# A change to a kernel

A Trainium2 kernel in raw Bass. Each change is traced through the code before it is run; then its result is given, and at the end why.

## The inputs

From the reference program:

~~~python
D_MODEL = 1024
BATCH = 1
SEQ = 512
DEPTH = 1
DEC_BATCH = 8
DEC_SEQ = 4
PAST_LEN = 2048
PAGE_SIZE = 128
POOL_WINDOWS = (2, 4, 8, 16)
N_POOL_GROUPS = len(POOL_WINDOWS)
POOL_GROUP = D_MODEL // 8
POOL_WIDTH = N_POOL_GROUPS * POOL_GROUP
POOL_BUF = max(POOL_WINDOWS) - 1
N_HEADS = 8
N_KV_HEADS = 2
HEAD_DIM = 64
GROUP = N_HEADS // N_KV_HEADS
Q_WIDTH = N_HEADS * HEAD_DIM
KV_WIDTH = N_KV_HEADS * HEAD_DIM
WINDOW = 128
ROPE_THETA = 10000.0
N_BRANCH = 2
IN_WIDTH = POOL_WIDTH + Q_WIDTH + 2 * KV_WIDTH + N_BRANCH * D_MODEL
D_FF = ((8 * D_MODEL // 3 + 127) // 128) * 128
ALPHA = (2.0 * DEPTH) ** 0.25
BETA = (8.0 * DEPTH) ** -0.25
LN_EPS = 1e-5
NEG_INF = -1e30
kernel_name = "hybrid_pool_swa_macaron_deepnorm_step"
_drawn_inputs = setup_inputs
def setup_inputs(seed: int = 0) -> dict:
    key = jax.random.key(seed)
    ks = jax.random.split(key, 32)
    f32 = jnp.float32
    wb = min(WINDOW, PAST_LEN)
    def nrm(k, shape, scale):
        return jax.random.normal(k, shape, f32) * scale
    L = DEPTH
    return {
        "x_prompt": nrm(ks[0], (BATCH, SEQ, D_MODEL), 1.0),
        "x_sample": nrm(ks[1], (DEC_BATCH, DEC_SEQ, D_MODEL), 1.0),
        "cache_pool_u": nrm(ks[2], (L, DEC_BATCH, POOL_BUF, POOL_WIDTH), 1.0),
        "cache_k_win": nrm(ks[3], (L, DEC_BATCH, wb, N_KV_HEADS, HEAD_DIM), 1.0),
        "cache_v_win": nrm(ks[4], (L, DEC_BATCH, wb, N_KV_HEADS, HEAD_DIM), 1.0),
        "w_in": nrm(ks[5], (L, D_MODEL, IN_WIDTH), D_MODEL ** -0.5),
        "pool_w_grp": nrm(ks[6], (L, N_POOL_GROUPS, POOL_GROUP, POOL_GROUP), POOL_GROUP ** -0.5),
        "pool_scale": 1.0 + nrm(ks[7], (L, POOL_WIDTH), 0.1),
        "attn_sinks": nrm(ks[8], (L, N_HEADS), 0.5),
        "w_pool_out": nrm(ks[9], (L, POOL_WIDTH, D_MODEL), POOL_WIDTH ** -0.5),
        "w_attn_out": nrm(ks[10], (L, Q_WIDTH, D_MODEL), Q_WIDTH ** -0.5),
        "w_out": nrm(ks[11], (L, D_MODEL, D_MODEL), BETA * D_MODEL ** -0.5),
        "ffn1_w1": nrm(ks[12], (L, D_MODEL, D_FF), D_MODEL ** -0.5),
        "ffn1_w3": nrm(ks[13], (L, D_MODEL, D_FF), D_MODEL ** -0.5),
        "ffn1_w2": nrm(ks[14], (L, D_FF, D_MODEL), BETA * D_FF ** -0.5),
        "ffn2_w1": nrm(ks[15], (L, D_MODEL, D_FF), D_MODEL ** -0.5),
        "ffn2_w3": nrm(ks[16], (L, D_MODEL, D_FF), D_MODEL ** -0.5),
        "ffn2_w2": nrm(ks[17], (L, D_FF, D_MODEL), BETA * D_FF ** -0.5),
        "ln1_g": 1.0 + nrm(ks[18], (L, D_MODEL), 0.02),
        "ln1_b": nrm(ks[19], (L, D_MODEL), 0.02),
        "ln2_g": 1.0 + nrm(ks[20], (L, D_MODEL), 0.02),
        "ln2_b": nrm(ks[21], (L, D_MODEL), 0.02),
        "ln3_g": 1.0 + nrm(ks[22], (L, D_MODEL), 0.02),
        "ln3_b": nrm(ks[23], (L, D_MODEL), 0.02),
    }
def setup_inputs(seed=0):
    import zlib
    import numpy as np
    out = dict(_drawn_inputs(seed))
    spreads = {}
    factors = {'attn_sinks': 48.981,
     'ln1_g': 2.865,
     'ln1_b': 2.783,
     'ln2_g': 7.78,
     'ln2_b': 16.409,
     'ln3_g': 22.589,
     'ln3_b': 23.235}
    for name, (base, spread) in spreads.items():
        noise = np.random.default_rng([zlib.crc32(name.encode()), seed]).standard_normal(out[name].shape)
        drawn = base * np.exp(spread * noise) if base else spread * noise
        out[name] = __import__('jax').numpy.asarray(drawn.astype(out[name].dtype))
    for name, factor in factors.items():
        out[name] = (out[name] * factor).astype(out[name].dtype)
    return out
~~~

## The kernel

This version passes the check below. Parts that the changes do not touch are left out, as marked.

~~~python
from contextlib import ExitStack
import numpy as np
import concourse.bass as bass
from concourse import mybir
P = 128
D = 1024
KD = D // P
SEQ = 512
DB, DS = 8, 4
NS = DB * DS
T = SEQ + NS
C = T // 2
PAST = 2048
FF = 2816
KF = FF // P // 2
POOLW = 512
WINDOWS = (2, 4, 8, 16)
NG = len(WINDOWS)
BUF = 15
SEG = BUF + DS
LINE = BUF + SEQ + DB * SEG
H, KV, HD = 8, 2, 64
GQ = H // KV
WIN = 128
NBLK = SEQ // WIN
CTXK = DB * WIN
SKEYS = CTXK + NS
QOFF, KOFF = POOLW, POOLW + H * HD
VOFF, GOFF = KOFF + KV * HD, KOFF + 2 * KV * HD
ALPHA = 2.0 ** 0.25
EPS = 1e-5
# ... lines 32 to 38 stand in the diff
FFN_UNITS = 2 * (UP + DOWN)
MIX_BASE = FFN_UNITS
WO_BASE = MIX_BASE + MIX1
# ... lines 42 to 44 left out
F32R = mybir.dt.float32r
ALU = mybir.AluOpType
ACT = mybir.ActivationFunctionType
# ... lines 48 to 56 stand in the diff
READS |= {f"S{n}": 4 for n in range(NBLK)} | {f"T{n}": 4 for n in range(1, NBLK)} | {f"PV{n}": 1 for n in range(NBLK)}
def freed(name):
    return sum(READS[r] for r in ROUNDS[:ROUNDS.index(name) + 1])
# ... lines 60 to 63 left out
def program(nc, a, out):
    ctx = ExitStack()
    with ctx:
        def sb(name, shape, dt=F32, where=None):
            return (where or ctx).enter_context(nc.sbuf_tensor(name, shape, dt))
        def sem(name):
            return ctx.enter_context(nc.semaphore(name))
        act_hi = sb("act_hi", [P, KD, T], F32R)
        act_lo = sb("act_lo", [P, KD, T], F32R)
        y = sb("y", [P, KD, T])
# ... lines 74 to 87 stand in the diff
        fsum = sb("fsum", [P, 2, C])
        rstd = sb("rstd", [P, C])
        p0 = sb("p0", [P, KD * C])
        tmp_a = sb("tmp_a", [P, 2, C])
        tmp_v = sb("tmp_v", [P, 2, C])
        tmp_r = sb("tmp_r", [P, C])
        sq = p0[:, :].rearrange("p (o t) -> p o t", o=KD)
        MAX, NEG_MAX, SINK, SUM, DEN, REC = range(6)
        with ExitStack() as ffn_mem:
# ... lines 97 to 111 stand in the diff
                p1 = sb("p1", [P, H * 2 * WIN], F32, branch_mem)
                with ExitStack() as line_mem:
# ... lines 114 to 124 stand in the diff
            m_lo = sb("m_lo", [P, KD, T], F32R, mix_mem)
        kctx = [m1[:, i, 0:4 * WIN].rearrange("p (b n) -> p b n", n=P) for i in range(2)]
        rows_k = p0[:, 2 * POOLW:2 * POOLW + 2 * P].rearrange("p (a n) -> p a n", a=2)
        uctx = p1[:, 0:POOLW]
        rows_u = p0[:, 0:2 * POOLW].rearrange("p (a n) -> p a n", a=2)
        psum = ctx.enter_context(nc.psum_tensor("psum", [P, 8, 512], F32))
        ident_in = sem("ident_in")
# ... lines 132 to 137 stand in the diff
        mm_done = [sem(f"mm_done{c}") for c in range(2)]
        evac = [sem(f"evac{c}") for c in range(2)]
        hid_hi_done = [sem(f"hid_hi_done{c}") for c in range(2)]
# ... lines 141 to 152 left out
        act_ready = [sem(f"act_ready{c}") for c in range(2)]
        turn_done = sem("turn_done")
        turn_read = sem("turn_read")
# ... lines 156 to 162 stand in the diff
        m_done = [sem(f"m_done{c}") for c in range(2)]
        att_mm = sem("att_mm")
# ... lines 165 to 189 left out
        def _(sp):
            def w_tiles(w, k0, kn):
                return w[0, k0 * P:(k0 + kn) * P, :].rearrange("(k p) n -> p k n", p=P)
            def load(slot, src, kn, cols):
                first = kn // 2 if kn <= KD else KD
                sp.dma_start(raw[:, slot, 0:first, :], src[:, 0:first, cols]).then_inc(raw_in[slot], 16)
# ... lines 196 to 229 stand in the diff
                raw_free(u)
                o = (m - (U_GB if m >= U_GB else U_GA)) // 2
                if m < U_Q:
                    load(slot, win_k, KD, slice(first_cols[m], first_cols[m] + P))
                elif m < U_GA:
                    for kv in range(KV):
                        c0 = QOFF + kv * GQ * HD + (m - U_Q) * HD
                        sp.dma_start(raw[:, slot, :, kv * HD:(kv + 1) * HD],
                                     win_k[:, :, c0:c0 + HD]).then_inc(raw_in[slot], 16)
                elif (m - U_GA) % 2 == 0:
                    c0 = GOFF + (m >= U_GB) * D + o * P
# ... lines 241 to 252 left out
            for i, (t0, n, _) in enumerate(TOK_TILES):
                sp.wait_ge(yout_done, 2 * i + 2)
                dst = out["y_prompt"][0, t0:t0 + n, :] if t0 < SEQ else out["y_sample"].rearrange("b t d -> (b t) d")
                sp.dma_start(dst, xin[0:n, i, :]).then_inc(stored, 16)
            sp.wait_ge(stored, 16 * len(TOK_TILES))
# ... lines 258 to 272 stand in the diff
            def feature_sum(l, c):
                for o in range(1, KD):
# ... lines 275 to 282 left out
                    ins = pool.tensor_tensor(fsum[:, c, :], first, y[:, o, tok(c)], ALU.add)
                    ins.then_inc(fsum_step if o < KD - 1 else fsum_done[c], 1)
            feature_sum(0, 0)
            feature_sum(0, 1)
            pool.wait_ge(mm_done[0], FFN_UNITS)
            pool.wait_ge(mm_done[1], FFN_UNITS)
            pool.memset(line[:, :, 0:BUF], 0.0).then_inc(win_step, 1)
            pool.dma_start(uctx[0:DB * BUF, :], a["cache_pool_u"][0].rearrange("b t w -> (b t) w")) \
                .then_inc(mixer_in, 16)
            for i in range(2):
# ... lines 293 to 320 stand in the diff
                    src = dst
            pool.wait_ge(att_free, freed("uout"))
            pool.dma_start(out["pool_u_prompt"][0, 0], rows_u[0:BUF, 0, :]).then_inc(side_stored, 16)
# ... lines 324 to 326 left out
            pool.wait_ge(att_free, freed("vkout"))
# ... lines 328 to 337 left out
        def _(act):
            def split(u, kn, at=None):
                s, r = (u if at is None else at) % SLOTS, (u if at is None else at) % RAWS
                act.wait_ge(raw_in[r], u * (32 // RAWS) + (32 - r * (32 // RAWS)))
                if at is not None or u >= SLOTS:
                    act.wait_ge(mm_done[1], u - (SLOTS - 1))
                n = min(kn, KD)
                ins = act.activation(ring_hi[:, s, 0:n, :], raw[:, r, 0:n, :], ACT.Copy)
                if kn > KD:
                    ins = act.activation(ext_hi[:, s, :, :], ext_raw[:, r, :, :], ACT.Copy)
                ins.then_inc(hi_done, 1)
# ... lines 349 to 353 left out
            def norm_affine(l, c):
# ... lines 355 to 357 left out
                for o in range(KD):
                    act.wait_ge(norm_done, 4 * l + 2 * c + o // 4 + 1)
                    act.activation(y[:, o, tok(c)], y[:, o, tok(c)], ACT.Identity, bias=ln_gb[:, 2 * l + 1, o:o + 1],
                                   scale=ln_gb[:, 2 * l, o:o + 1]).then_inc(aff_done, 1)
            def through(u, c, func, at=None, scale=1.0):
                act.wait_ge(mm_done[c], u + 1)
                act.wait_ge(evac[c], u)
                act.activation(tmp_a[:, c, :], psum[:, bank_of(u if at is None else at, c), 0:C], func, scale=scale) \
                    .then_inc(evac[c], 1)
# ... lines 367 to 370 left out
            def ffn(l, base, y_n):
                for half in range(2):
# ... lines 373 to 386 left out
                    with act.Fori(0, 4) as i:
                        for j in range(4):
                            up_step(2 + j, i * 4 + (b + 2 + j), KD)
                    for s in range(18, UP + LAG):
                        up_step(s, b + s, unit_kind(b + s + 2))
                    b += UP
                    for s in range(DOWN + LAG):
                        if s < DOWN:
                            residual(b + s, 0, y_n + s, 0.5)
                        if s >= LAG:
                            residual(b + s - LAG, 1, y_n + s - LAG, 0.5)
                            if b + s + 2 < UNITS:
                                split(b + s + 2, unit_kind(b + s + 2))
                        if half == 1 and s == DOWN - 1:
                            norm_squares(l, 0)
# ... lines 402 to 416 stand in the diff
                u = MIX_BASE + m
                bank = bank_of(u, c)
                if m < U_V:
# ... lines 420 to 430 stand in the diff
                    act.wait_ge(evac[c], u)
                    act.activation(vT[:, tok(c)], psum[:, bank, 0:C], ACT.Copy).then_inc(evac[c], 1)
                elif m >= U_GA and (m - U_GA) % 2 == 0:
                    through(u, c, ACT.Sigmoid)
            def copy_out(dst, src):
                act.activation(dst, src, ACT.Copy).then_inc(att_free, 1)
# ... lines 437 to 462 left out
            def exps(i):
                act.wait_ge(neg_done, i + 1)
                st = soft[:, i % 2]
                if i == NBLK:
                    parts = [(p0[:, kv * SKEYS:(kv + 1) * SKEYS], kv) for kv in range(KV)]
                else:
                    pb = (p0, p1)[i % 2][:, 0:H * 2 * WIN].rearrange("p (h k) -> p h k", h=H)
                    parts = [(pb[:, h, (WIN if i == 0 else 0):2 * WIN], h) for h in range(H)]
                for part, h in parts:
                    act.activation(part, part, ACT.Exp, bias=st[:, NEG_MAX, h:h + 1], accum_out=st[:, SUM, h:h + 1])
                act.activation(st[:, SINK, 0:len(parts)], st[:, SINK, 0:len(parts)], ACT.Exp).then_inc(exp_done, 1)
            for s in range(MIX1 + LAG):
# ... lines 475 to 478 left out
                if s >= LAG:
                    epilogue(s - LAG, 1)
                    split(MIX_BASE + s + 2, unit_kind(MIX_BASE + s + 2))
# ... lines 482 to 489 stand in the diff
                if s >= LAG:
                    residual(WO_BASE + s - LAG, 1, y_before(1) + s - LAG, 1.0)
                    split(WO_BASE + s + 2, unit_kind(WO_BASE + s + 2))
# ... lines 493 to 497 left out
            ffn(2, FFN2_BASE, 3 * DOWN)
            norm_squares(2, 1)
# ... lines 500 to 506 stand in the diff
        @block.vector
        def _(dve):
            steps = [0]
            def step(ins):
                ins.then_inc(v_step, 1)
                steps[0] += 1
                dve.wait_ge(v_step, steps[0])
            def split(u, kn, at=None):
                s, r = (u if at is None else at) % SLOTS, (u if at is None else at) % RAWS
                dve.wait_ge(hi_done, u + 1)
                n = min(kn, KD)
                ins = dve.tensor_tensor(ring_lo[:, s, 0:n, :], raw[:, r, 0:n, :], ring_hi[:, s, 0:n, :], ALU.subtract)
                if kn > KD:
                    ins = dve.tensor_tensor(ext_lo[:, s, :, :], ext_raw[:, r, :, :], ext_hi[:, s, :, :], ALU.subtract)
                ins.then_inc(lo_done, 1)
            def hidden(u, c, n, f, at):
                dve.wait_ge(mm_done[c], u + 1)
                dve.wait_ge(evac[c], u)
                if not isinstance(n, int) or n:
                    dve.wait_ge(hid_done[c], n)
                dve.tensor_tensor(tmp_v[:, c, :], psum[:, bank_of(at, c), 0:C], tmp_a[:, c, :], ALU.mult) \
                    .then_inc(evac[c], 1)
                dve.wait_ge(evac[c], u + 1)
# ... lines 530 to 534 left out
                dve.tensor_tensor(lo, v, hi, ALU.subtract).then_inc(hid_done[c], 1)
            def residual(u, c, o, factor):
                dve.wait_ge(evac[c], u + 1)
# ... lines 538 to 558 left out
            def split_act(l, c):
                for i in range(KD // 2):
# ... lines 561 to 564 left out
                    dve.tensor_tensor(act_lo[:, 2 * i:2 * i + 2, tok(c)], v, hi, ALU.subtract).then_inc(act_ready[c], 1)
            def ffn(l, base, hid_n):
                for half in range(2):
# ... lines 568 to 587 left out
                    for s in range(DOWN + LAG):
                        if s < DOWN:
                            residual(b + s, 0, s, 1.0 if half else ALPHA)
                        if s >= LAG:
                            residual(b + s - LAG, 1, s - LAG, 1.0 if half else ALPHA)
                            if b + s + 2 < UNITS:
                                split(b + s + 2, unit_kind(b + s + 2))
                        if half == 1 and s == DOWN - 1:
                            norm_center(l, 0)
# ... lines 597 to 609 stand in the diff
                dve.wait_ge(mm_done[c], u + 1)
                dve.wait_ge(evac[c], u)
                dve.wait_ge(evac[1 - c], u - LAG if c == 0 else u + LAG + 1)
                x = psum[:, bank_of(u, c), 0:C]
                step(dve.tensor_tensor(tmp_v[:, c, :], x, cos_sin[:, 0, tok(c)], ALU.mult))
                half = HD // 2
                for q in range(0, P, half):
                    to = q + half if q % HD == 0 else q - half
                    ins = dve.tensor_tensor(tmp_r[to:to + half, :], x[q:q + half, :],
                                            cos_sin[q:q + half, 1, tok(c)], ALU.mult)
                step(ins)
                dve.tensor_tensor(dst, tmp_v[:, c, :], tmp_r[:, :], ALU.add).then_inc(evac[c], 1)
            def epilogue(m, c):
# ... lines 623 to 625 left out
                elif U_Q <= m < U_GA:
                    rotate(u, c, qT[:, m - U_Q, tok(c)])
                    if m == U_GA - 1 and c == 1:
                        dve.wait_ge(evac[1], u + 1)
                        dve.tensor_copy(q_new[:, :].rearrange("p (j t) -> p j t", j=GQ), qT[:, :, SEQ:T]) \
                            .then_inc(q_new_done, 1)
                elif m >= U_GA and (m - U_GA) % 2 == 1:
                    dve.wait_ge(mm_done[c], u + 1)
                    dve.wait_ge(evac[c], u)
                    prod = psum[:, bank_of(u, c), 0:C]
                    if m < U_GB:
                        dve.tensor_tensor(m1[:, (m - U_GA) // 2, tok(c)], prod, tmp_a[:, c, :], ALU.mult) \
                            .then_inc(evac[c], 1)
# ... lines 639 to 642 left out
                    dve.tensor_tensor(tmp_v[:, c, :], prod, tmp_a[:, c, :], ALU.mult).then_inc(evac[c], 1)
                    dve.wait_ge(evac[c], u + 1)
                    step(dve.tensor_tensor(tmp_v[:, c, :], tmp_v[:, c, :], m1[:, o, tok(c)], ALU.add))
                    step(dve.tensor_copy(m_hi[:, o, tok(c)], tmp_v[:, c, :]))
                    dve.tensor_tensor(m_lo[:, o, tok(c)], tmp_v[:, c, :], m_hi[:, o, tok(c)], ALU.subtract) \
# ... lines 648 to 666 stand in the diff
                for i in range(2):
                    g = 2 * (name == "grp1") + i
                    for c in range(2):
                        v = rstd[:, :]
# ... lines 671 to 678 left out
            def scores(name):
                dve.wait_ge(att_mm, written(name))
                if name in ("Sa", "Sb"):
                    i, kv = NBLK, "ab".index(name[1])
                    if kv == 0:
                        dve.wait_ge(att_mm, written("T2"))
# ... lines 685 to 711 left out
            def divide(i):
                dve.wait_ge(exp_done, i + 1)
                st = soft[:, i % 2]
                if i == NBLK:
                    pb, hn = p0[:, 0:KV * SKEYS].rearrange("p (h k) -> p h k", h=KV), KV
                else:
                    k0 = WIN if i == 0 else 0
                    pb = (p0, p1)[i % 2][:, 0:H * 2 * WIN].rearrange("p (h k) -> p h k", h=H)[:, :, k0:2 * WIN]
                    hn = H
                step(dve.tensor_tensor(st[:, DEN, 0:hn], st[:, SUM, 0:hn], st[:, SINK, 0:hn], ALU.add))
                step(dve.reciprocal(st[:, REC, 0:hn], st[:, DEN, 0:hn]))
                for h in range(hn):
                    ins = dve.tensor_scalar(pb[:, h, :], pb[:, h, :], st[:, REC, h:h + 1], None, ALU.mult)
                ins.then_inc(prob_done, 1)
            def attended(name):
                dve.wait_ge(att_mm, written(name))
                if name == "PVs":
                    t0, n = SEQ, NS
                else:
                    t0, n = int(name[2]) * WIN, WIN
# ... lines 732 to 735 left out
            for s in range(MIX1 + LAG):
# ... lines 737 to 743 left out
                for name in STAGES.get(s, []):
                    if name == "uout":
                        pooled()
                    elif name in ("grp0", "grp1"):
                        grouped(name)
                    elif name[0] == "S":
# ... lines 750 to 758 stand in the diff
                if s >= LAG:
                    residual(WO_BASE + s - LAG, 1, s - LAG, ALPHA)
                    split(WO_BASE + s + 2, unit_kind(WO_BASE + s + 2))
# ... lines 762 to 770 left out
        def _(pe):
# ... lines 772 to 775 left out
            def part(u, c, kn, x_hi, x_lo, at=None, ready=None):
                s = (u if at is None else at) % SLOTS
                banks = 2 if MIX_BASE <= (u if at is None else at) < FFN2_BASE else 4
                bank = bank_of(u if at is None else at, c)
                pe.wait_ge(lo_done, u + 1)
                if at is not None or u >= banks:
                    pe.wait_ge(evac[c], u - (banks - 1))
                for k in range(kn):
# ... lines 784 to 788 left out
                    ins = pe.matmul(o, weights(s, k, False), x_hi[:, k, tok(c)], start=False, stop=k == kn - 1)
                ins.then_inc(mm_done[c], 1)
            def act_wait(l, c):
                return lambda k: pe.wait_ge(act_ready[c], (KD // 2) * l + k // 2 + 1) if k % 2 == 0 else None
            def mean(l, c):
                pe.wait_ge(fsum_done[c], l + 1)
                pe.wait_ge(consts_in, 16 * CONST_DMAS)
                pe.wait_ge(evac[1], (FFN_UNITS - LAG if c == 0 else FFN_UNITS) if l == 0 else 0) if l == 0 else None
                pe.matmul(psum[:, stat_bank(l, c), 0:C], mean_w[:, 0:P], fsum[:, c, :], start=True, stop=True) \
                    .then_inc(mean_done[c], 1)
            def variance(l, c):
                pe.wait_ge(sqsum_done, 2 * l + c + 1)
                pe.matmul(psum[:, stat_bank(l, c), 0:C], mean_w[:, 0:P], sq[:, 0, :], start=True, stop=True) \
                    .then_inc(var_done, 1)
            def ffn(l, base, act_l, hid_n):
                for half in range(2):
                    b = base + half * (UP + DOWN)
                    fresh = half == 0
                    def up(s, u, c):
                        ready = act_wait(act_l, c) if isinstance(u, int) and u == base else None
                        part(u, c, KD, act_hi, act_lo, at=s, ready=ready)
# ... lines 810 to 816 stand in the diff
                        up_static(s, 0)
                        up_static(s - LAG, 1)
                    with pe.Fori(0, 4) as i:
                        for j in range(4):
                            s = LAG + 4 + j
                            part(i * 4 + (b + s), 0, KD, act_hi, act_lo, at=b + s)
                            part(i * 4 + (b + s - LAG), 1, KD, act_hi, act_lo, at=b + s - LAG)
                    for s in range(UP, UP + LAG):
                        up_static(s - LAG, 1)
                    b += UP
                    def hid_wait(c):
                        return lambda k: pe.wait_ge(hid_done[c], hid_n + k + 1)
                    for s in range(DOWN + LAG):
                        if s < DOWN:
                            part(b + s, 0, KF, hid_hi, hid_lo, ready=hid_wait(0) if s == 0 else None)
                        if s >= LAG:
                            part(b + s - LAG, 1, KF, hid_hi, hid_lo, ready=hid_wait(1) if s == LAG else None)
                        if half == 1 and s == DOWN - 1:
                            mean(l, 0)
                        if half == 1 and s == DOWN:
# ... lines 837 to 848 stand in the diff
                pe.wait_ge(aff_done, KD * (4 + c + 1))
                if c == 0:
                    pe.wait_ge(evac[0], UNITS)
                if i >= 3:
                    pe.wait_ge(yout_done, 2 * (i - 3) + 2)
                for o in range(KD):
                    ins = pe.transpose(psum[0:n, out_bank(i) + o // 4, (o % 4) * P:(o % 4 + 1) * P],
# ... lines 856 to 871 stand in the diff
                elif name == "kctx":
                    for b in range(DB):
                        ins = pe.transpose(psum[:, 5 + b // 4, (b % 4) * P:(b % 4 + 1) * P], kctx[b // 4][:, b % 4, :],
                                           ident[:, :])
                elif name == "uout":
                    for c in range(2):
                        pe.wait_ge(evac[c], MIX_BASE + NG)
                    for g in range(NG):
                        pe.transpose(psum[0:BUF, 4, g * P:(g + 1) * P], line[:, g, SEQ:SEQ + BUF], ident[:, :])
                        ins = pe.transpose(psum[0:NS, 5, g * P:(g + 1) * P], u_new[:, g, :], ident[:, :])
                elif name == "vkout":
                    for c in range(2):
                        pe.wait_ge(evac[c], MIX_BASE + U_K + 1)
                    for n in range(NBLK):
                        pe.transpose(psum[:, 4, n * P:(n + 1) * P], vT[:, n * WIN:(n + 1) * WIN], ident[:, :])
                    pe.transpose(psum[0:NS, 5, 0:P], vT[:, SEQ:T], ident[:, :])
                    pe.transpose(psum[:, 6, 0:P], kT[:, SEQ - WIN:SEQ], ident[:, :])
# ... lines 889 to 896 stand in the diff
                        n = SEQ - C
                        seg = z[:, BUF + SEQ:LINE].rearrange("p (b s) -> p b s", s=SEG)[:, :, BUF:SEG]
                        pe.matmul(psum[:, 4 + 2 * i, 0:C], w, z[:, BUF:BUF + C], start=True, stop=True)
                        pe.matmul(psum[:, 5 + 2 * i, 0:n], w, z[:, BUF + C:BUF + SEQ], start=True, stop=True)
                        ins = pe.matmul(psum[:, 5 + 2 * i, n:C], w, seg, start=True, stop=True)
                elif name in ("Sa", "Sb"):
# ... lines 903 to 908 left out
                    ins = pe.matmul(psum[:, 6, 0:NS], q, kT[h, SEQ:T], start=True, stop=True)
                elif name[0] == "S":
                    n = int(name[1])
# ... lines 912 to 917 stand in the diff
                        h = slice(kv * HD, (kv + 1) * HD)
                        for j in range(GQ):
                            at = (j % 2) * 2 * WIN
                            ins = pe.matmul(psum[:, 4 + 2 * kv + j // 2, at + k0:at + 2 * WIN],
                                            qT[h, j, n * WIN:(n + 1) * WIN], kT[h, keys], start=True, stop=True)
                elif name in ("Ta", "Tb"):
# ... lines 924 to 929 left out
                    ins = pe.transpose(psum[0:NS, 6, 0:P], pk[:, CTXK:SKEYS], ident[:, :])
                elif name[0] == "T":
# ... lines 932 to 934 left out
                    for kt in range(1 if n == 0 else 0, 2):
                        for h in range(H):
                            ins = pe.transpose(psum[:, 4 + 2 * kt + h // GQ, (h % GQ) * P:(h % GQ + 1) * P],
# ... lines 938 to 956 left out
            def mix_part(m, c):
# ... lines 958 to 960 left out
                elif m < U_GB:
                    if m == U_GA + 1:
                        pe.wait_ge(poolz_done, 2 * NG)
                    part(u, c, NG, pz_hi, pz_lo)
                else:
                    if m == U_GB + 1:
                        pe.wait_ge(att_free, freed("PVs" if c else "PV2"))
# ... lines 968 to 989 left out
            ffn(2, FFN2_BASE, 2, 2 * KF)
            for i, (t0, n, c) in enumerate(TOK_TILES):
# ... lines 992 to 1003 stand in the diff
    freqs = f(THETA) ** (f(-2.0) * np.arange(HD // 2, dtype=f) / f(HD))
    ang = tok_pos[None, :] * freqs[:, None].astype(f)
    cos, sin = np.cos(ang), np.sin(ang)
    cos_sin = np.stack([np.concatenate([cos, cos] * KV), np.concatenate([sin, -sin] * KV)], axis=1).astype(f)
    q = np.arange(WIN)[:, None]
    k = np.arange(WIN)[None, :]
    band = np.concatenate([np.where(k >= q, 0, NEG), np.where(k <= q, 0, NEG)], axis=1).astype(f)
    b, t = np.arange(P)[:, None] % NS // DS, np.arange(P)[:, None] % DS
    ck, nk = np.arange(CTXK)[None, :], np.arange(NS)[None, :]
    smask = np.concatenate([np.where((ck // WIN == b) & (ck % WIN >= t), 0, NEG),
# ... lines 1014 to 1036 left out
~~~

## The check

Each version is built for the chip and then run in the instruction-level simulator with its race detector on. The run must end, and the outputs must be finite and agree with the reference within bounds. A version can fail by a data race, a semaphore race, a deadlock, NaN or inf, wrong values, a read of memory that it has not written, or a refusal by the build. The simulator fills memory that was never written with NaN and refuses most reads of bytes that still belong to an earlier tile.

## Change 1, to the kernel above

~~~diff
--- before.py
+++ after.py
@@ -32,7 +32,7 @@
 THETA = 10000.0
 NEG = -1e30
 SLOTS = 4
-RAWS = 2
+RAWS = 4
 LAG = 2
 UP, DOWN = 2 * KF, KD
 MIX1 = 42
@@ -48,9 +48,10 @@
 AX = mybir.AxisListType
 U_V, U_K, U_Q, U_GA, U_GB = 4, 5, 6, 10, 26
 TOK_TILES = [(0, 128, 0), (128, 128, 0), (256, 16, 0), (272, 128, 1), (400, 112, 1), (512, 32, 1)]
-STAGES = {3: ["poolctx", "kctx"], 6: ["uout"], 8: ["grp0", "grp1"], 9: ["vkout"], 11: ["S0"], 14: ["S1"], 15: ["T0"],
-          16: ["PV0"], 17: ["S2"], 18: ["T1"], 19: ["PV1"], 20: ["S3"], 21: ["T2"], 22: ["PV2"],
-          23: ["Sa", "Sb"], 24: ["T3"], 25: ["PV3"], 26: ["Ta", "Tb"], 28: ["PVs"]}
+STAGES = {1: ["poolctx"], 2: ["kctx"], 6: ["uout"], 7: ["grp0"], 8: ["grp1"], 9: ["vkout"], 11: ["S0"], 13: ["T0"],
+          14: ["S1"], 15: ["PV0"], 16: ["T1"], 17: ["S2"], 18: ["PV1"], 19: ["T2"], 20: ["S3"], 21: ["PV2"],
+          22: ["T3"], 23: ["Sa", "Sb"], 24: ["PV3"], 25: ["Ta", "Tb"], 27: ["PVs"]}
+EXP_AT = [12, 15, 18, 21, 24]
 ROUNDS = [name for step in sorted(STAGES) for name in STAGES[step]]
 READS = {"poolctx": NG, "kctx": 2, "uout": 2, "grp0": 4, "grp1": 4, "vkout": 4, "Sa": 3, "Sb": 3, "Ta": 3, "Tb": 3,
          "T0": 2, "PVs": 1}
@@ -74,14 +75,14 @@
         ring_hi = sb("ring_hi", [P, SLOTS, KD, P], F32R)
         ring_lo = sb("ring_lo", [P, SLOTS, KD, P], F32R)
         raw = sb("raw", [P, RAWS, KD, P])
-        cos_sin = sb("cos_sin", [P, 2, T])
         band = sb("band", [P, 2 * WIN])
         smask = sb("smask", [P, SKEYS])
         ident = sb("ident", [P, P])
         mean_w = sb("mean_w", [P, P + 1])
         inv_cnt = sb("inv_cnt", [P, NG, max(WINDOWS)])
-        ln_gb = sb("ln_gb", [P, 6, KD])
-        pscale = sb("pscale", [P, NG])
+        vecs = sb("vecs", [P, VEC_ROWS])
+        ln_gb = vecs[:, 0:6 * KD].rearrange("p (i k) -> p i k", i=6)
+        pscale = vecs[:, 6 * KD:VEC_ROWS]
         sinks = sb("sinks", [P, H])
         sinks_s = sb("sinks_s", [P, KV])
         soft = sb("soft", [P, 2, 6, H])
@@ -97,15 +98,23 @@
             ext_hi = sb("ext_hi", [P, SLOTS, KF - KD, P], F32R, ffn_mem)
             ext_lo = sb("ext_lo", [P, SLOTS, KF - KD, P], F32R, ffn_mem)
             ext_raw = sb("ext_raw", [P, RAWS, KF - KD, P], F32, ffn_mem)
+            with ExitStack() as x_mem:
+                xin = sb("xin", [P, len(TOK_TILES), D], F32, x_mem)
+                vec_rows = sb("vec_rows", [VEC_ROWS, P], F32, x_mem)
             hid_hi = sb("hid_hi", [P, KF, T], F32R, ffn_mem)
             hid_lo = sb("hid_lo", [P, KF, T], F32R, ffn_mem)
-            xin = sb("xin", [P, len(TOK_TILES), D], F32, ffn_mem)
         with ExitStack() as mix_mem:
             m1 = sb("m1", [P, KD, T], F32, mix_mem)
+            with ExitStack() as early_mem:
+                cos_sin = sb("cos_sin", [P, 2, T], F32, early_mem)
+                vT = sb("vT", [P, T], F32, early_mem)
+                grp_w = sb("grp_w", [P, NG, P], F32, early_mem)
             att_lo = sb("att_lo", [P, GQ, T], F32R, mix_mem)
             with ExitStack() as q_mem:
                 qT = sb("qT", [P, GQ, T], F32, q_mem)
             att_hi = sb("att_hi", [P, GQ, T], F32R, mix_mem)
+            with ExitStack() as win_mem:
+                wins = sb("wins", [P, NG + 2, LINE], F32, win_mem)
             with ExitStack() as branch_mem:
                 pz_hi = sb("pz_hi", [P, NG, T], F32R, branch_mem)
                 pz_lo = sb("pz_lo", [P, NG, T], F32R, branch_mem)
@@ -114,11 +123,9 @@
                     line = sb("line", [P, NG, LINE], F32, line_mem)
                 pT = sb("pT", [P, 4 * LINE], F32, branch_mem)
                 kT = sb("kT", [P, T], F32, branch_mem)
-                vT = sb("vT", [P, T], F32, branch_mem)
                 vN = sb("vN", [P, NBLK + 1, P], F32, branch_mem)
                 kctxT = sb("kctxT", [P, CTXK], F32, branch_mem)
                 vctx = sb("vctx", [P, DB, P], F32, branch_mem)
-                grp_w = sb("grp_w", [P, NG, P], F32, branch_mem)
                 u_new = sb("u_new", [P, NG, NS], F32, branch_mem)
                 q_new = sb("q_new", [P, GQ * NS], F32, branch_mem)
             m_hi = sb("m_hi", [P, KD, T], F32R, mix_mem)
@@ -132,6 +139,8 @@
         consts_in = sem("consts_in")
         x_in = [sem(f"x_in{i}") for i in range(len(TOK_TILES))]
         raw_in = [sem(f"raw_in{i}") for i in range(RAWS)]
+        vec_in = sem("vec_in")
+        vecs_done = sem("vecs_done")
         mixer_in = sem("mixer_in")
         hi_done = sem("hi_done")
         lo_done = sem("lo_done")
@@ -156,7 +165,6 @@
         v_step = sem("v_step")
         win_step = sem("win_step")
         win_done = sem("win_done")
-        win_read = sem("win_read")
         q_new_done = sem("q_new_done")
         z_done = sem("z_done")
         poolz_done = sem("poolz_done")
@@ -196,34 +204,39 @@
                 dst = raw[:, slot, first:kn, :] if kn <= KD else ext_raw[:, slot, :, :]
                 sp.dma_start(dst, src[:, first:kn, cols]).then_inc(raw_in[slot], 16)
             def raw_free(u):
-                sp.wait_ge(lo_done, u - (RAWS - 1))
+                if not isinstance(u, int) or u >= RAWS:
+                    sp.wait_ge(lo_done, u - (RAWS - 1))
             def ffn_loads(base, w1, w3, w2):
                 w1k, w3k = w_tiles(w1, 0, KD), w_tiles(w3, 0, KD)
                 for half in range(2):
                     b, c0 = base + half * (UP + DOWN), half * KF * P
-                    for n, w in enumerate((w1k, w3k)):
-                        if b + n >= RAWS:
+                    for n in range(6):
+                        if b + n:
                             raw_free(b + n)
-                        load(n, w, KD, slice(c0, c0 + P))
-                    with sp.Fori(1, KF) as f:
-                        for n, w in enumerate((w1k, w3k)):
-                            raw_free(f * 2 + (b + n))
-                            load(n, w, KD, bass.ds(f * P + c0, P))
+                            load((b + n) % RAWS, (w1k, w3k)[n % 2], KD,
+                                 slice(c0 + n // 2 * P, c0 + (n // 2 + 1) * P))
+                    with sp.Fori(1, (KF - 1) // 2) as i:
+                        for n in range(4):
+                            raw_free(i * 4 + (b + 2 + n))
+                            load((b + 2 + n) % RAWS, (w1k, w3k)[n % 2], KD,
+                                 bass.ds(i * (2 * P) + (c0 + (1 + n // 2) * P), P))
                     w2k = w_tiles(w2, half * KF, KF)
-                    with sp.Fori(0, DOWN // 2) as o:
-                        for n in range(2):
-                            raw_free(o * 2 + (b + UP + n))
-                            load(n, w2k, KF, bass.ds(o * (2 * P) + n * P, P))
+                    with sp.Fori(0, DOWN // 4) as o:
+                        for n in range(4):
+                            raw_free(o * 4 + (b + UP + n))
+                            load((b + UP + n) % RAWS, w2k, KF, bass.ds(o * (4 * P) + n * P, P))
             for i, (t0, n, _) in enumerate(TOK_TILES):
                 src = a["x_prompt"][0, t0:t0 + n, :] if t0 < SEQ else a["x_sample"].rearrange("b t d -> (b t) d")
                 sp.dma_start(xin[0:n, i, :], src).then_inc(x_in[i], 16)
                 if i == 0:
                     sp.dma_start(ident[:, :], a["c_ident"]).then_inc(ident_in, 16)
+                if i == 2:
+                    load(0, w_tiles(a["ffn1_w1"], 0, KD), KD, slice(0, P))
             ffn_loads(0, a["ffn1_w1"], a["ffn1_w3"], a["ffn1_w2"])
             win_k = w_tiles(a["w_in"], 0, KD)
             wpo_k = w_tiles(a["w_pool_out"], 0, NG)
             wo_k = w_tiles(a["w_out"], 0, KD)
-            first_cols = [g * P for g in range(NG)] + [VOFF, KOFF]
+            first_cols = [g * P for g in reversed(range(NG))] + [VOFF, KOFF]
             for m in range(MIX1):
                 u = MIX_BASE + m
                 slot = u % RAWS
@@ -258,15 +271,17 @@
             sp.wait_ge(side_stored, 16 * SIDE_STORES)
         @block.gpsimd
         def _(pool):
-            loads = [(mean_w[:, :], a["c_mean"]), (cos_sin[:, :, :], a["c_cos_sin"]), (band[:, :], a["c_band"]),
-                     (smask[:, :], a["c_smask"]), (inv_cnt[:, :, :], a["c_inv_cnt"]),
-                     (pscale[:, :], a["pool_scale"][0].rearrange("(g p) -> p g", p=P)),
+            pool.wait_ge(x_in[-1], 16)
+            for i, name in enumerate(("ln1_g", "ln1_b", "ln2_g", "ln2_b", "ln3_g", "ln3_b")):
+                pool.dma_start(vec_rows[i * KD:(i + 1) * KD, :], a[name][0].rearrange("(k p) -> k p", p=P)) \
+                    .then_inc(vec_in, 16)
+            pool.dma_start(vec_rows[6 * KD:VEC_ROWS, :], a["pool_scale"][0].rearrange("(g p) -> g p", p=P)) \
+                .then_inc(vec_in, 16)
+            loads = [(mean_w[:, :], a["c_mean"]), (band[:, :], a["c_band"]), (smask[:, :], a["c_smask"]),
                      (sinks[:, :], a["attn_sinks"][0:1, :].broadcast_to([P, H]))]
             for j in range(GQ):
                 src = a["attn_sinks"][0:1, :].rearrange("a (k j) -> a j k", j=GQ)[:, j, :]
                 loads.append((sinks_s[j * NS:(j + 1) * NS, :], src.broadcast_to([NS, KV])))
-            for i, name in enumerate(("ln1_g", "ln1_b", "ln2_g", "ln2_b", "ln3_g", "ln3_b")):
-                loads.append((ln_gb[:, i, :], a[name][0].rearrange("(k p) -> p k", p=P)))
             assert len(loads) == CONST_DMAS
             for dst, src in loads:
                 pool.dma_start(dst, src, allow_slow_non_contiguous=True).then_inc(consts_in, 16)
@@ -293,28 +308,27 @@
                 pool.dma_start(kctx[i], a["cache_k_win"][0, 4 * i:4 * i + 4].rearrange("b t h d -> t b (h d)")) \
                     .then_inc(mixer_in, 16)
             pool.dma_start(vctx[:, :, :], a["cache_v_win"][0].rearrange("b t h d -> t b (h d)")).then_inc(mixer_in, 16)
+            pool.dma_start(inv_cnt[:, :, :], a["c_inv_cnt"]).then_inc(mixer_in, 16)
+            pool.dma_start(cos_sin[:, :, :], a["c_cos_sin"]).then_inc(mixer_in, 16)
             pool.dma_start(grp_w[:, :, :], a["pool_w_grp"][0].rearrange("g c d -> c g d")).then_inc(mixer_in, 16)
             for name, src, n in (("k_win_sample", "cache_k_win", WIN), ("v_win_sample", "cache_v_win", WIN),
                                  ("pool_u_sample", "cache_pool_u", BUF)):
                 pool.dma_start(out[name][0, :, 0:n - DS], a[src][0, :, DS:n]).then_inc(side_stored, 16)
-            sums = [p1[:, i * LINE:(i + 1) * LINE] for i in range(3)]
-            pool.wait_ge(evac[0], MIX_BASE + NG)
-            pool.wait_ge(evac[1], MIX_BASE + NG)
             pool.wait_ge(att_free, freed("poolctx"))
             steps = 1
-            pool.wait_ge(win_step, steps)
-            for g in range(NG):
-                if g:
-                    pool.wait_ge(win_done, g)
+            for n, g in enumerate(reversed(range(NG))):
+                for c in range(2):
+                    pool.wait_ge(evac[c], MIX_BASE + n + 1)
+                pool.wait_ge(win_step, steps)
+                if n:
+                    pool.wait_ge(win_done, n)
                 src = line[:, g, :]
                 for i in range(g + 1):
                     sh = 1 << i
                     lo = 2 * sh - 1
                     if i:
                         pool.wait_ge(win_step, steps)
-                    if i == g and g:
-                        pool.wait_ge(win_read, g)
-                    dst = sums[2] if i == g else sums[i % 2]
+                    dst = wins[:, g if i == g else NG + i % 2, :]
                     ins = pool.tensor_tensor(dst[:, lo:LINE], src[:, lo:LINE], src[:, lo - sh:LINE - sh], ALU.add)
                     ins.then_inc(win_done if i == g else win_step, 1)
                     steps += i < g
@@ -402,15 +416,19 @@
                         if half == 1 and s == DOWN:
                             norm_affine(l, 0)
                     y_n += DOWN
-            act.wait_ge(consts_in, 16 * CONST_DMAS)
             for i, (t0, n, _) in enumerate(TOK_TILES):
                 act.wait_ge(turn_done, i + 1)
                 for h in range(2):
                     ins = act.activation(y[:, 4 * h:4 * h + 4, t0:t0 + n],
-                                         psum[:, 2 * (i % 4) + h, 0:4 * n].rearrange("p (o t) -> p o t", o=4), ACT.Copy)
+                                         psum[:, in_bank(i) + h, 0:4 * n].rearrange("p (o t) -> p o t", o=4), ACT.Copy)
                 ins.then_inc(turn_read, 1)
-                if i in (2, 3, 4, 5):
-                    split(i - 2, KD)
+                if i == 2:
+                    split(0, KD)
+                    split(1, KD)
+            act.wait_ge(turn_done, len(TOK_TILES) + 1)
+            act.activation(vecs[:, :], psum[:, VEC_BANK, 0:VEC_ROWS], ACT.Copy).then_inc(vecs_done, 1)
+            split(2, KD)
+            split(3, KD)
             ffn(0, 0, 0)
             norm_squares(0, 1)
             def epilogue(m, c):
@@ -420,11 +438,11 @@
                     act.wait_ge(mm_done[c], u + 1)
                     act.wait_ge(evac[c], u)
                     n = C if c == 0 else SEQ - C
-                    ins = act.activation(line[:, m, BUF + c * C:BUF + c * C + n], psum[:, bank, 0:n], ACT.Copy)
+                    ins = act.activation(line[:, NG - 1 - m, BUF + c * C:BUF + c * C + n], psum[:, bank, 0:n], ACT.Copy)
                     if c == 1:
-                        seg = line[:, m, BUF + SEQ:LINE].rearrange("p (b s) -> p b s", s=SEG)[:, :, BUF:SEG]
+                        seg = line[:, NG - 1 - m, BUF + SEQ:LINE].rearrange("p (b s) -> p b s", s=SEG)[:, :, BUF:SEG]
                         act.activation(seg, psum[:, bank, n:C].rearrange("p (b s) -> p b s", s=DS), ACT.Copy)
-                        ins = act.activation(u_new[:, m, :], psum[:, bank, n:C], ACT.Copy)
+                        ins = act.activation(u_new[:, NG - 1 - m, :], psum[:, bank, n:C], ACT.Copy)
                     ins.then_inc(evac[c], 1)
                 elif m == U_V:
                     act.wait_ge(mm_done[c], u + 1)
@@ -482,8 +500,8 @@
                 for name in STAGES.get(s, []):
                     if name in ("poolctx", "kctx", "uout", "vkout") or name[0] == "T":
                         att_copies(name)
-                    if name in EXP_AFTER:
-                        exps(EXP_AFTER.index(name))
+                if s in EXP_AT:
+                    exps(EXP_AT.index(s))
             for s in range(KD + LAG):
                 if s < KD:
                     residual(WO_BASE + s, 0, y_before(1) + s, 1.0)
@@ -500,7 +518,7 @@
             for i, (t0, n, c) in enumerate(TOK_TILES):
                 if i == 3:
                     norm_affine(2, 1)
-                act.wait_ge(turn_done, len(TOK_TILES) + i + 1)
+                act.wait_ge(turn_done, len(TOK_TILES) + i + 2)
                 for h in range(2):
                     act.activation(xin[0:n, i, 512 * h:512 * h + 512], psum[0:n, out_bank(i) + h, :], ACT.Copy) \
                         .then_inc(yout_done, 1)
@@ -597,13 +615,10 @@
                         if half == 1 and s == DOWN:
                             norm_scale(l, 0)
             for c in range(2):
-                if c:
-                    for u in range(2):
-                        split(u, KD)
                 dve.wait_ge(turn_read, 3 * c + 3)
                 split_act(0, c)
-            for u in range(2, SLOTS):
-                split(u, KD)
+                for u in range(2 * c, 2 * c + 2):
+                    split(u, KD)
             ffn(0, 0, 0)
             norm_center(0, 1)
             def rotate(u, c, dst):
@@ -648,19 +663,20 @@
                         .then_inc(m_done[c], 1)
             def pooled():
                 dve.wait_ge(att_mm, written("uout"))
-                for g, w in enumerate(WINDOWS):
-                    dve.wait_ge(win_done, g + 1)
-                    total = p1[:, 2 * LINE:3 * LINE]
+                dve.wait_ge(mixer_in, 16 * MIXER_DMAS)
+                for n, g in enumerate(reversed(range(NG))):
+                    w = WINDOWS[g]
+                    dve.wait_ge(win_done, n + 1)
+                    total = wins[:, g, :]
                     head = slice(BUF, BUF + max(WINDOWS))
                     tail = slice(BUF + max(WINDOWS), LINE)
-                    if g:
-                        dve.wait_ge(z_done, g)
+                    if n:
+                        dve.wait_ge(z_done, n)
                     step(dve.tensor_tensor(rstd[:, 0:max(WINDOWS)], total[:, head], inv_cnt[:, g, :], ALU.mult))
-                    dve.tensor_tensor(line[:, g, head], rstd[:, 0:max(WINDOWS)], line[:, g, head], ALU.subtract) \
-                        .then_inc(z_done, 1)
+                    dve.tensor_tensor(line[:, g, head], rstd[:, 0:max(WINDOWS)], line[:, g, head], ALU.subtract)
                     dve.scalar_tensor_tensor(out=line[:, g, tail], in0=total[:, tail], scalar=1.0 / w,
                                              in1=line[:, g, tail], op0=ALU.mult, op1=ALU.subtract) \
-                        .then_inc(win_read, 1)
+                        .then_inc(z_done, 1)
             def grouped(name):
                 dve.wait_ge(att_mm, written(name))
                 before = freed_before(name)
@@ -750,9 +766,8 @@
                         scores(name)
                     elif name[0:2] == "PV":
                         attended(name)
-                for i, step_n in enumerate(DIVIDE_AT):
-                    if step_n == s:
-                        divide(i)
+                if s in EXP_AT:
+                    divide(EXP_AT.index(s))
             for s in range(KD + LAG):
                 if s < KD:
                     residual(WO_BASE + s, 0, s, ALPHA)
@@ -810,7 +825,15 @@
                     def up_static(s, c):
                         part(b + s, c, KD, act_hi, act_lo, ready=act_wait(act_l, c) if fresh and s == 0 else None)
                     up_static(0, 0)
+                    if l == 0 and half == 0:
+                        for i in range(3, len(TOK_TILES)):
+                            turn_in(i)
+                        pe.wait_ge(vec_in, 16 * VEC_DMAS)
+                        pe.transpose(psum[:, VEC_BANK, 0:VEC_ROWS], vec_rows[:, :], ident[0:VEC_ROWS, 0:VEC_ROWS]) \
+                            .then_inc(turn_done, 1)
                     up_static(1, 0)
+                    if l == 0 and half == 0:
+                        pe.wait_ge(vecs_done, 1)
                     if l == 2 and half == 0:
                         variance(1, 1)
                     for s in range(LAG, LAG + 4):
@@ -837,12 +860,13 @@
                             variance(l, 0)
                     hid_n += KF
                 mean(l, 1)
-            def turn_in(i, t0, n):
+            def turn_in(i):
+                t0, n, _ = TOK_TILES[i]
                 pe.wait_ge(x_in[i], 16)
-                if i >= 4:
-                    pe.wait_ge(turn_read, i - 3)
+                if i >= 3:
+                    pe.wait_ge(turn_read, i - 2)
                 for o in range(KD):
-                    ins = pe.transpose(psum[:, 2 * (i % 4) + o // 4, (o % 4) * n:(o % 4 + 1) * n],
+                    ins = pe.transpose(psum[:, in_bank(i) + o // 4, (o % 4) * n:(o % 4 + 1) * n],
                                        xin[0:n, i, o * P:(o + 1) * P], ident[0:n, 0:n])
                 ins.then_inc(turn_done, 1)
             def turn_out(i, t0, n, c):
@@ -856,16 +880,15 @@
                                        y[:, o, t0:t0 + n], ident[:, :])
                 ins.then_inc(turn_done, 1)
             pe.wait_ge(ident_in, 16)
-            for i, (t0, n, _) in enumerate(TOK_TILES):
-                turn_in(i, t0, n)
-            pe.wait_ge(turn_read, len(TOK_TILES))
+            for i in range(3):
+                turn_in(i)
             ffn(0, 0, 0, 0)
             def attend(name):
                 if name != ROUNDS[0]:
                     pe.wait_ge(att_free, freed_before(name))
                 if name == "poolctx":
-                    pe.wait_ge(act_ready[1], KD)
-                    pe.wait_ge(mixer_in, 16 * 5)
+                    pe.wait_ge(evac[1], FFN_UNITS)
+                    pe.wait_ge(mixer_in, 16 * MIXER_DMAS)
                     for g in range(NG):
                         ins = pe.transpose(psum[:, 4, g * P:g * P + DB * BUF], uctx[0:DB * BUF, g * P:(g + 1) * P],
                                            ident[0:DB * BUF, 0:DB * BUF])
@@ -889,8 +912,7 @@
                     ins = pe.transpose(psum[0:NS, 7, 0:P], kT[:, SEQ:T], ident[:, :])
                 elif name in ("grp0", "grp1"):
                     g0 = 2 * (name == "grp1")
-                    pe.wait_ge(win_read, g0 + 2)
-                    pe.wait_ge(z_done, g0 + 2)
+                    pe.wait_ge(z_done, NG)
                     for i in range(2):
                         z = line[:, g0 + i, :]
                         w = grp_w[:, g0 + i, :]
@@ -912,6 +934,7 @@
                     if n == 0:
                         for c in range(2):
                             pe.wait_ge(evac[c], MIX_BASE + U_GA)
+                            pe.wait_ge(act_ready[c], KD)
                     k0 = WIN if n == 0 else 0
                     keys = slice((n - 1) * WIN + k0, (n + 1) * WIN)
                     for kv in range(KV):
@@ -992,12 +1015,16 @@
                 if i == 3:
                     variance(2, 1)
                 turn_out(i, t0, n, c)
+VEC_BANK = 1
+def in_bank(i):
+    return 2 + 2 * (i % 3)
 def out_bank(i):
     return 2 * (i % 3)
-CONST_DMAS = 7 + GQ + 6
+CONST_DMAS = 4 + GQ
+MIXER_DMAS = 7
+VEC_DMAS = 7
+VEC_ROWS = 6 * KD + NG
 SIDE_STORES = 3 + 1 + DB + 2 + 2 * DB
-EXP_AFTER = ["S0", "S1", "S2", "S3", "Sb"]
-DIVIDE_AT = [12, 14, 17, 20, 24]
 def constants():
     f = np.float32
     tok_pos = np.concatenate([np.arange(SEQ), PAST + np.tile(np.arange(DS), DB)]).astype(f)
~~~

### Trace

1. The hunks, in order.
- `RAWS` goes from 2 to 4. `raw`, `ext_raw` and `raw_in` grow with it.
- `STAGES` is reordered, and `EXP_AT` replaces `EXP_AFTER` and `DIVIDE_AT`.
- `vecs` holds `ln_gb` and `pscale`; `cos_sin` leaves the permanent area.
- `xin` and `vec_rows` lie under `hid_hi`/`hid_lo`; `cos_sin`, `vT`, `grp_w` lie under `att_lo`; `wins` lies under `pz_hi`/`pz_lo`.
- `vec_in` and `vecs_done` are added, `win_read` is removed.
- SP: FFN load loops by four, unit 0 loaded early, `first_cols` reversed.
- Pool: vector rows loaded contiguously, `inv_cnt`/`cos_sin` move to `mixer_in`, windows run in reverse.
- ACT: `in_bank`, a copy of `VEC_BANK`, `line` index `NG - 1 - m`, exps by `EXP_AT`, final `turn_done` offset +2.
- DVE: startup order, `pooled`, divides by `EXP_AT`.
- PE: `turn_in(3..5)` and the vector transpose move between units 0 and 1; waits in `poolctx`, `grp`, `S0` change.
- Constants: `VEC_BANK = 1`, `in_bank`, DMA counts.

2. Raw slots. For unit u, ACT waits `u * 8 + (32 - r * 8)`. Unit 0: 32; unit 1: 8+32-8 = 32; unit 4: 64; unit 7: 56+32-24 = 64. Each load gives 2 x 16 on its slot's semaphore, so these agree. `raw_free(u)` waits for `lo_done >= u-3`, which means unit u-4 is consumed. Closed.

3. Load loops. The static part covers n = 0..5. The loop has i = 1..4 and n = 0..3, giving units b+6..b+21. For i=1, n=0 the column block is 2+1 = 3, which is right for unit 6. Down: o = 0..1 gives b+22..b+29. For b = 30 the slots are (30+n)%4, and steps of 4 keep them constant. Unit 0 is skipped by `if b + n:` and loaded in the token loop. Closed.

4. Space, in bytes per partition. act/y: 52224; rings: 32768; raw: 16384; small tensors: 7164; fsum to tmp_r with p0: 17408. Sum: 125948. Mixer peak: m1 17408, att_lo 8704, qT 8704, pz 17408, p1 8192, pT 10864, kT 2176, vN 2560, kctxT 4096, vctx 4096, u_new 512, q_new 512 = 85232. Total: 211180, below about 212,800. The FFN side is 18432+47872 = 66304, smaller. It fits.

5. Does `xin` under `hid_hi` get destroyed early? The first hidden value needs `mm_done[0]` for unit 1. That matmul follows the transposes of `xin` and `vec_rows` in PE order, and the Trainium skill (TensorE page) states that matmuls complete in program order. At the end, ACT writes `xin` only after `turn_done`, raised by a `turn_out` transpose behind every hidden read. Closed.

6. Startup PSUM. `in_bank(i)` is 2+2*(i%3): i=0 banks 2,3; i=1 banks 4,5; i=2 banks 6,7; i=3,4,5 the same three pairs again. `turn_in(3)` waits `turn_read >= 1`, `turn_in(5)` waits for 3. These reuse waits are right.
The PE order in the first half is now:
- `up_static(0, 0)`;
- `turn_in(3)`, `turn_in(4)`, `turn_in(5)`;
- `pe.transpose(psum[:, VEC_BANK, 0:VEC_ROWS], ...)`, with `turn_done` reaching 7;
- `up_static(1, 0)`;
- `pe.wait_ge(vecs_done, 1)`.
ACT reads bank 1 with `act.activation(vecs[:, :], psum[:, VEC_BANK, 0:VEC_ROWS], ACT.Copy)` after `turn_done >= 7`. Only that read raises `vecs_done`. Does unit 1 write a bank still being read?

7. The body of `bank_of` is left out, so every possible mapping is tested. `part` waits `evac[c] >= u - (banks - 1)` with banks = 4, so unit u reuses unit u-4's bank and units 0 and 1 of chunk 0 are live together in different banks. The turn-in tiles occupy banks 2 to 7, leaving banks 0 and 1.
- Unit 0 in bank 0, unit 1 in bank 1: unit 1 overwrites the vector transpose.
- Unit 1 in any of banks 2..7: it overwrites a tile of `turn_in(3..5)`, whose `turn_read` 4..6 PE has not awaited.
- Unit 0 in bank 1: the vector transpose lands on unit 0's unevacuated sums.
- Unit 0 in 2..7: `turn_in(3..5)` lands on it.
Every mapping conflicts. `VEC_BANK = 1`, and the wait placed so that it protects only what comes after unit 1, fit the first case.

8. Is unit 1 held back by something else? `part(1, 0, ...)` waits `lo_done >= 2`. `at` is None and 1 < 4, so there is no `evac` wait; s = 1 has no `act_wait`. ACT runs `split(0, KD)` and `split(1, KD)` at i == 2, before the copies of tiles 3..5 and before the `vecs` copy. DVE does `split_act(0, 0)` after `turn_read >= 3`, then splits 0 and 1. So `lo_done` reaches 2 with no dependence on the vector copy. PE goes from the transpose straight into matmuls, whose results DVE evacuates as `psum[:, bank_of(at, c), 0:C]`, columns 0..271, covering columns 0..51 of the vector rows. ACT's read is ordered after the transpose but not before unit 1. The Trainium skill (PSUM page) says a TensorE write against a ScalarE read in one bank and quadrant raises a collision, without arbitration.

9. Remaining places. `MIXER_DMAS = 7`: uctx, kctx x2, vctx, inv_cnt, cos_sin, grp_w = 7. `rotate` first reads `cos_sin` after `mm_done` of a unit that follows `poolctx` in PE order, and `poolctx` waits `mixer_in >= 112`. `VEC_DMAS` 7 = 6+1; `CONST_DMAS` 8 = 4+4.

10. Windows, n=0, g=3: wins[4], wins[5], wins[4], wins[3], with `win_step` waits 1, 2, 3, 4; scratch reuse for g=2 waits `win_done >= 1`. `grp` waits `z_done >= 4` before `pz` can cover `wins`. Exps at 12 follow S0 at 11 and precede T0 at 13; Sa at 23 follows T2 at 19. `poolctx` no longer waits for `act_ready[1]`; whether bank 4 is a statistics bank depends on the omitted `stat_bank`.

11. The ranking: the unordered bank access at unit 1 is met first, at startup, and some bank conflict holds on every possible bank mapping. The `poolctx` bank question is later and undecided. The forecast is a data race on PSUM between the PE matmuls of unit 1 and the ACT copy of the turned vectors.

Verdict before the run: it fails with a data race (chance of passing: 5 in 100).

### Result

The version failed with a data race.

~~~text
PsumBankConflict: PSUM bank conflict (core 0): Activation READ(psum) and the earlier PE WRITE(psum) both use PSUM bank 1, partitions 0-31, and nothing orders them: the earlier instruction is PE instruction #80 and engine Activation is only synchronized with PE instructions through #73.
Prior Instruction I-4184 :  PE Matmult out=[dt.float32@psum_set+512:[[4096, 128], [1, 272]]] in=[dt.float32r@act_hi_set+1088:[[4352, 128], [1, 272]], dt.float32r@ring_hi_set+1280:[[4096, 128], [1, 128]]] start_tensor_calc=False stop_tensor_calc=False tile_size=(128, 128) tile_position=(0, 0) 
Current Instruction I-966 : ACT Activation wait:S[turn_done]>=7 out=[dt.float32@vecs_set:[[52, 128], [1, 52]]] in=[dt.float32@psum_set+512:[[4096, 128], [1, 52]], 0, 1, 0] func=ActivationFunctionType.Copy  update:S[vecs_done]++1
~~~

## Trying a fix

Step 8 found it. PE #80 writes `psum_set+512`, 272 columns of bank 1, from ring slot 1: unit 1, chunk 0. ACT's 52-column `vecs` copy is synchronized only through #73. `vecs_done` must be awaited before `up_static(1, 0)`, because the existing wait protects only later writes.

~~~diff
--- before.py
+++ after.py
@@ -832,7 +832,7 @@
                         pe.transpose(psum[:, VEC_BANK, 0:VEC_ROWS], vec_rows[:, :], ident[0:VEC_ROWS, 0:VEC_ROWS]) \
                             .then_inc(turn_done, 1)
-                    up_static(1, 0)
                     if l == 0 and half == 0:
                         pe.wait_ge(vecs_done, 1)
+                    up_static(1, 0)
                     if l == 2 and half == 0:
                         variance(1, 1)
~~~

PE now issues unit 1 only after ACT has read bank 1. The wait cannot close a cycle: ACT needs turn-ins 3 to 5 and the vector transpose, all ahead of it on PE, and splits 0 and 1 precede the copy. Counts and space stay unchanged. The remaining risk is a fault hidden until now, chiefly the earlier `poolctx` and `kctx` rounds against statistics banks, which rest on left-out lines. Chance of passing: 82 in 100.

The patched version passed the check.

The run confirms that the one wait, moved ahead of `up_static(1, 0)`, closes the race; the patched version was not run on a chip. It cures the fault with the order needed and nothing beyond it. Given up is the overlap of unit 1 with ACT's copies of tiles 3 to 5 and of the turned vectors; unit 0 still runs ahead of them. The printed lines show no other place to mend.

## Why change 1 failed

The rule is that of the Trainium skill's PSUM page: a TensorE write and a ScalarE access to one bank and quadrant must be ordered, whichever comes first. Before the change, `pe.wait_ge(turn_read, len(TOK_TILES))` stood ahead of `ffn`, so ACT had finished every turn-in read before unit 0, and no vectors were turned through PSUM. On a chip the pair could raise a collision error and leave wrong vectors.

The trace in hindsight. Steps 6 to 8 decided it, and they hold: the transpose, unit 1 and the late `vecs_done` wait in PE order, with ACT's read ordered only behind the transpose.

Step 7 had to work without `bank_of`, which is left out. It tested each mapping and called unit 0 in bank 0, unit 1 in bank 1 the fitting case; the message confirms unit 1 in bank 1. The space sum recounts to 125948 + 85232 = 211180, below about 212,800.

Step 10 left open whether `poolctx` meets a statistics bank, since `stat_bank` is left out. The patched version keeps the `poolctx` waits as the change wrote them, and it passed, so the check found no fault there.

To carry over. When a one-off transpose is slipped between matmul units whose first trips skip the `evac` wait, list each unit's bank and check that the wait for the transpose's reader stands before the next unit that writes that bank, not after it.
